# A change to a kernel

A Trainium2 kernel in raw Bass. Each change is traced through the code before it is run; then its result is given, and at the end why.

## The inputs

From the reference program:

~~~python
D_MODEL = 1024
BATCH = 1
SEQ = 512
DEPTH = 2
CHUNK = 64
N_META = 16
BLOCK_Q = 128
EPS = 1e-6
SB_HEADS = 8
SB_HEAD_DIM = D_MODEL // 16
SB_WIDTH = SB_HEADS * SB_HEAD_DIM
CONV_CH = D_MODEL // 2
CONV_K = 3
IN_COLS = 3 * SB_WIDTH + 3 * CONV_CH
POOL_WINDOWS = (2, 4, 8, 16)
POOL_CH = D_MODEL // len(POOL_WINDOWS)
PEER_HEADS = 8
PEER_NKEYS = 128
PEER_N = PEER_NKEYS * PEER_NKEYS
PEER_TOPK = 16
PEER_HALF = 128
PEER_TOKEN_BLOCK = 128
N_EVEN = (DEPTH + 1) // 2
N_ODD = DEPTH // 2
kernel_name = 'hybrid_stickbreak_conv_pool_peer_encoder'
_drawn_inputs = setup_inputs
def setup_inputs(seed: int = 0) -> dict:
    key = jax.random.key(seed)
    ks = jax.random.split(key, 16)
    f32 = jnp.float32
    nrm = lambda k, shape, scale: jax.random.normal(k, shape, f32) * scale
    gain = lambda k, shape: 1.0 + 0.02 * jax.random.normal(k, shape, f32)
    return {
        'x': nrm(ks[0], (BATCH, SEQ, D_MODEL), 1.0),
        'meta_tokens': nrm(ks[1], (N_META, D_MODEL), 1.0),
        'even_norm_g': gain(ks[2], (N_EVEN, D_MODEL)),
        'even_w_in': nrm(ks[3], (N_EVEN, D_MODEL, IN_COLS), D_MODEL ** -0.5),
        'even_q_norm_g': gain(ks[4], (N_EVEN, SB_HEAD_DIM)),
        'even_k_norm_g': gain(ks[5], (N_EVEN, SB_HEAD_DIM)),
        'even_conv_w': nrm(ks[6], (N_EVEN, CONV_K, CONV_CH), CONV_K ** -0.5),
        'even_w_out': nrm(ks[7], (N_EVEN, SB_WIDTH + CONV_CH, D_MODEL), (SB_WIDTH + CONV_CH) ** -0.5),
        'odd_norm_g': gain(ks[8], (N_ODD, D_MODEL)),
        'odd_pool_w': nrm(ks[9], (N_ODD, len(POOL_WINDOWS), POOL_CH, POOL_CH), POOL_CH ** -0.5),
        'odd_pool_scale': gain(ks[10], (N_ODD, D_MODEL)),
        'ffn_norm_g': gain(ks[11], (DEPTH, D_MODEL)),
        'peer_w_query': nrm(ks[12], (DEPTH, D_MODEL, PEER_HEADS * 2 * PEER_HALF), D_MODEL ** -0.5),
        'peer_sub_keys': nrm(ks[13], (DEPTH, 2, PEER_HEADS, PEER_NKEYS, PEER_HALF), PEER_HALF ** -0.5),
        'peer_u': nrm(ks[14], (DEPTH, PEER_N, D_MODEL), D_MODEL ** -0.5),
        'peer_v': nrm(ks[15], (DEPTH, PEER_N, D_MODEL), PEER_HEADS ** -0.5),
    }
def setup_inputs(seed=0):
    import zlib
    import numpy as np
    out = dict(_drawn_inputs(seed))
    spreads = {}
    factors = {'even_q_norm_g': 4.287,
     'even_k_norm_g': 3.897,
     'odd_norm_g': 10.816,
     'odd_pool_scale': 10.066,
     'ffn_norm_g': 2.998}
    for name, (base, spread) in spreads.items():
        noise = np.random.default_rng([zlib.crc32(name.encode()), seed]).standard_normal(out[name].shape)
        drawn = base * np.exp(spread * noise) if base else spread * noise
        out[name] = __import__('jax').numpy.asarray(drawn.astype(out[name].dtype))
    for name, factor in factors.items():
        out[name] = (out[name] * factor).astype(out[name].dtype)
    return out
~~~

## The kernel

This version passes the check below. Parts that the changes do not touch are left out, as marked.

~~~python
import itertools
import numpy as np
import concourse.bass as bass
from concourse import mybir
from contextlib import ExitStack
F32 = mybir.dt.float32
BF16 = mybir.dt.bfloat16
U32 = mybir.dt.uint32
ALU = mybir.AluOpType
ACT = mybir.ActivationFunctionType
AX = mybir.AxisListType
P = 128
D = 1024
KD = D // P
META = 16
SEQ = 512
XT = SEQ // P
TILES = XT + 1
HEADS = 8
DH = 64
# ... lines 21 to 26 left out
CHUNK = 16
TILE_CHUNKS = P // CHUNK
PAIRS = TILE_CHUNKS // 2
TILE_ROWS = TILE_CHUNKS * CHUNK
# ... lines 31 to 35 left out
RUN = CHUNK // 2
RUNS = TILE_ROWS // RUN
PARTS = 4
PART = D // PARTS
LISTS = 4
WINDOWS = (2, 4, 8, 16)
BIG = 1e30
GELU_A = 2 * 0.7978845608028654
GELU_B = GELU_A * 0.044715
class Steps:
    def __init__(self, eng, sem, base=0):
        self.eng, self.sem, self.base, self.n = eng, sem, base, 0
    def did(self, ins):
        ins.then_inc(self.sem, 1)
        self.n += 1
    def settle(self):
        self.eng.wait_ge(self.sem, self.base + self.n)
def wait(eng, sem, value):
    if not (isinstance(value, int) and value <= 0):
        eng.wait_ge(sem, value)
def apart(eng):
# ... lines 57 to 63 stand in the diff
class Place:
    def __init__(self, j, i):
        self.row = i if j is None else CHUNK + TILE_ROWS * j + i
        self.group = ORDER[self.row]
        before = [n for n in range(self.row) if ORDER[n] == self.group]
        self.uses = len(before)
        self.side = self.uses % 2
        self.dotted = before[-1] + 1 if self.uses > 0 else None
        self.summed = before[-2] + 1 if self.uses > 1 else None
def first_piece(job):
    return 0 if isinstance(job, int) and job == 0 else PAIRS * job - (PAIRS - 1)
def rows_of(tile):
    return META if tile == XT else P
def block_of(b):
    return slice(P * b, P * b + (META if b == XT else P))
def cols_of(tile):
    return slice(0, META) if tile == XT else slice(META + P * tile, META + P * tile + P)
def program(nc, x, x_T, x_cat, meta_tokens, mixer_small, even_w_in, even_w_out, odd_norm_g, odd_pool_w, odd_pool_scale, ffn_norm_g, peer_w_query,
            keys_T, peer_uv, peer_vu, out):
    ctx = ExitStack()
    mixer = ExitStack()
    with ctx:
# ... lines 86 to 96 left out
        psum = ctx.enter_context(nc.psum_tensor("psum", [P, 8, 512], F32))
# ... lines 98 to 194 left out
        FA, FB = psum[:, 6, :], psum[:, 7, :]
# ... lines 196 to 242 left out
        s_mix = sem("mixer_added")
# ... lines 244 to 252 left out
        s_hbT = sem("hbT_copied")
        s_hd = sem("hb_kept_for_dots")
        s_q_ps = sem("query_multiplied")
        s_q = sem("query_copied")
        s_qT_ps = sem("query_transposed")
        s_qT = sem("queryT_copied")
# ... lines 259 to 325 left out
        META_ROWS = hres[0:META, XT, :]
# ... lines 327 to 423 left out
        def expert_constants(pool):
# ... lines 425 to 452 left out
            assert c.n == SETUP_STEPS, c.n
        SETUP_STEPS = 4 + 3 + P // META + BLOCKS + 2
        def late_constants(pool):
# ... lines 456 to 458 left out
            assert c.n == CLEARED
        def band_of_window(pool, g):
# ... lines 461 to 474 left out
            assert c.n == BAND_STEPS, c.n
# ... lines 476 to 485 left out
        def mixer_tensor(pe):
# ... lines 487 to 530 left out
            def transpose_qk(h, par):
# ... lines 532 to 534 left out
                for i, src in enumerate((qs[par], ks[par])):
# ... lines 536 to 571 left out
            def attend(h, par):
                pe.wait_ge(s_v_in, h + 1)
                for segment, blocks in enumerate(((3, XT, 2), (1,), (0,))):
                    pe.wait_ge(s_w, 3 * h + segment + 1)
                    for b in blocks:
                        rows = rows_of(b)
                        last = nc.tensor.matmul(psum[0:DH, 4 * par, out_cols(b)], vs[par][0:rows, b, :],
                                                z_cols(wts, b)[0:rows, :], start=(b == 3), stop=True, skip_group_check=True)
# ... lines 580 to 614 left out
            head(HEADS - 2, 0)
            head(HEADS - 1, 1, more=False)
            pe.wait_ge(s_att, 2 * HEADS)
            pe.wait_ge(s_conv, 4)
            pe.wait_ge(s_wout, 16)
            pe.wait_ge(s_x[XT], 16)
            for c in range(4):
                nc.tensor.matmul(psum[32 * c:32 * c + META, 0, 0:256], ident[0:META, 0:META], META_ROWS[:, 256 * c:256 * c + 256],
                                 start=True, stop=False)
            for k in range(KD):
                for c in range(4):
                    last = nc.tensor.matmul(psum[32 * c:32 * c + META, 0, 0:256], catT[:, k, cols_of(XT)],
                                            w_out_sb[:, k, 256 * c:256 * c + 256], start=False, stop=(k == KD - 1))
                    if k == KD - 1:
                        last.then_inc(s_mproj, 1)
        PROJECTED = [XT] + list(range(XT))
        def late_bank(i):
            return psum[:, 3, :] if i in (4, 6) else LATE_BANK
        BANK_FREE = {4: 2, 5: 2, 6: 3, 7: 4, 8: 6, 9: 7}
        def project_tensor(pe, i):
            t, half = PROJECTED[i // 2], i % 2
# ... lines 636 to 652 stand in the diff
                pe.wait_ge(s_mix, BANK_FREE[i])
                nc.tensor.matmul(late_bank(i), ident[:, :], hres[:, t, c], start=True, stop=False)
                return
            ins = nc.tensor.matmul(late_bank(i), catT[:, k, cols_of(t)], w_out_sb[:, k, c], start=False, stop=(k == KD - 1))
            if k == KD - 1:
                ins.then_inc(s_proj, 1)
        def add_projected(dve, i):
            dve.wait_ge(s_proj, i - 1)
            t, c = PROJECTED[i // 2], slice(512 * (i % 2), 512 * (i % 2) + 512)
            dve.wait_ge(s_x[t], 16)
            v = hres[0:rows_of(t), t, c]
            nc.vector.tensor_tensor(v, v, psum[0:rows_of(t), i % 4, :], ALU.add).then_inc(s_mix, 1)
        def take_projected(act, i):
            act.wait_ge(s_proj, i - 1)
            t, half = PROJECTED[i // 2], i % 2
            nc.scalar.copy(hres[:, t, 512 * half:512 * half + 512], late_bank(i)).then_inc(s_mix, 1)
        def mixer_scalar(act):
            nc.scalar.preload_act_table_set("natural_log_exp_and_others")
            act.wait_ge(s_const, MIXER_CONSTANTS)
            a = Steps(act, s_act)
            for b in range(TILES):
# ... lines 674 to 708 left out
            def copy_qk(h, par):
                act.wait_ge(s_qkT_ps, h + 1)
                for i, (dst, gain) in enumerate(((qT[par], qg8), (kT[par], kg))):
# ... lines 712 to 734 left out
            def copy_out(h, par, block):
                act.wait_ge(s_av, h + 1)
                rows = slice(DH * par, DH * par + DH)
                nc.scalar.copy(catT[rows, block, META:META + SEQ], psum[0:DH, 4 * par, :]).then_inc(s_att, 1)
                nc.scalar.copy(catT[rows, block, 0:META], psum[0:DH, 4 * par + 1, 0:META]).then_inc(s_att, 1)
# ... lines 740 to 763 left out
        def mixer_vector(dve):
# ... lines 765 to 808 left out
            def scale_qk(h, par):
                if not (isinstance(h, int) and h < 2):
                    dve.wait_ge(s_qkT_ps, h - 1)
                for i, dst in enumerate((qs[par], ks[par])):
                    scale = rqk[:, :, bass.ds(h + HEADS * i, 1)].to_broadcast([P, TILES, DH])
                    nc.vector.tensor_tensor(dst[:, :, :], qkv[:, :, i, bass.ts(h, DH)], scale, ALU.mult).then_inc(s_qk_in, 1)
            def softplus(h, par):
                s = Steps(dve, s_soft, HEAD_STEPS * h)
                t = sp[par]
                for segment, logs in enumerate((6, 8, 9)):
# ... lines 819 to 844 left out
                assert s.n == HEAD_STEPS
# ... lines 846 to 879 left out
        def norm_scalar(act, job, n, src):
            wait(act, s_hb, job)
            if not (isinstance(job, int) and job < 2):
                act.wait_ge(s_qT_ps, first_piece(job) - 1)
            apart(act)
            nc.scalar.activation(squares[0:n, :], src, ACT.Square, accum_out=ss[0:n, 0:1]).then_inc(s_hsq, 1)
            act.wait_ge(s_hsq, 2 * job + 1)
            nc.scalar.activation(rstd[0:n, 0:1], ss[0:n, 0:1], ACT.Ln, scale=1.0 / D, bias=eps_col[0:n, :]).then_inc(s_hsq, 1)
            act.wait_ge(s_hsq, 2 * job + 2)
            nc.scalar.activation(rstd[0:n, 0:1], rstd[0:n, 0:1], ACT.Exp, scale=-0.5).then_inc(s_hguess, 1)
        def transposed_scalar(act, job, n):
            act.wait_ge(s_hbT_ps, job + 1)
            for half in range(2):
                nc.scalar.copy(hbT[:, 4 * half:4 * half + 4, 0:n],
                               (FA, FB)[half][:, 0:4 * n].rearrange("p (k n) -> p k n", k=4)).then_inc(s_hbT, 1)
        def norm_vector(dve, job, n, src, layer):
            dve.wait_ge(s_hguess, job + 1)
            newton(dve, Steps(dve, s_hnewton, (NEWTON + 1) * job), rstd[0:n, 0:1], ss[0:n, 0:1], D, rstd[0:n, 0:1], s_hnewton)
            dve.wait_ge(s_hnewton, (NEWTON + 1) * (job + 1))
            dve.wait_ge(s_ffng, 16 * (layer + 1))
            hb_free(dve, job)
            nc.vector.scalar_tensor_tensor(out=hb_of(job)[0:n, :], in0=src, scalar=rstd[0:n, 0:1], in1=ffn_g[0:n, :],
                                           op0=ALU.mult, op1=ALU.mult).then_inc(s_hb, 1)
            dve.wait_ge(s_hb, job + 1)
        def hb_free(dve, job):
            wait(dve, s_hbT_ps, job)
# ... lines 906 to 920 left out
        def fill_tensor(pe, f):
            job, b = f // RUNS + 1, f % BLOCKS
            pe.wait_ge(s_hb, job + 1)
            if f:
                pe.wait_ge(s_dot, CHUNK + RUN * (f - 1))
            else:
                pe.wait_ge(s_mix, 5)
            for half in range(2):
                c = slice(512 * half, 512 * half + 512)
                for g in range(BLOCKS):
                    nc.tensor.matmul(rows_for((f + 1) % 2)[BLOCK * g:BLOCK * g + BLOCK, c],
                                     ident[:, BLOCK * b:BLOCK * b + BLOCK], hb_of(job)[:, c],
                                     start=True, stop=True).then_inc(s_fill, 1)
        def start_tensor(pe, job, n, layer):
            pe.wait_ge(s_hb, job + 1)
            pe.wait_ge(s_keys, 16 * (layer + 1))
            pe.wait_ge(s_wq, 16 * KD * (layer + 1))
            if isinstance(job, int) and job == 2:
                pe.wait_ge(s_read, first_piece(2))
            elif not isinstance(job, int) or job > 2:
                pe.wait_ge(s_routed, first_piece(job) + 1)
            wait(pe, s_hbT, 2 * job)
            wait(pe, s_qT, first_piece(job))
            for k in range(KD):
                last = nc.tensor.transpose((FA, FB)[k // 4][:, n * (k % 4):n * (k % 4) + n], hb_of(job)[0:n, P * k:P * k + P],
                                           ident[0:n, 0:n])
            last.then_inc(s_hbT_ps, 1)
        def query_tensor(pe, piece, s, n, k0, k1, dst):
            for k in range(k0, k1):
                ins = nc.tensor.matmul(dst[0:n, :], hbT[:, k, 0:n], wq[:, k, bass.ts(s, 512)],
                                       start=(k == 0), stop=(k == KD - 1))
            if k1 == KD:
                ins.then_inc(s_q_ps, 1)
        def query_scalar(act, piece, n, src):
            act.wait_ge(s_q_ps, piece + 1)
            nc.scalar.copy(q_sb[0:n, :], src[0:n, :]).then_inc(s_q, 1)
        def queryT_tensor(pe, piece, n):
            pe.wait_ge(s_q, piece)
            apart(pe)
            for i in range(LISTS):
                last = nc.tensor.transpose(FB[:, n * i:n * i + n], q_sb[0:n, P * i:P * i + P], ident[0:n, 0:n])
            last.then_inc(s_qT_ps, 1)
        def queryT_scalar(act, piece, n):
            act.wait_ge(s_qT_ps, piece)
            nc.scalar.copy(q_T[:, :, 0:n], FB[:, 0:LISTS * n].rearrange("p (a n) -> p a n", a=LISTS)).then_inc(s_qT, 1)
        GROUPS = HEADS // 2
        def meta_queries_tensor(pe):
            pe.wait_ge(s_hbT, 2)
            for k in range(KD):
                for g in range(GROUPS):
                    last = nc.tensor.matmul(FA[32 * g:32 * g + 32, :], hbT[:, k, 0:32], wq[:, k, 512 * g:512 * g + 512],
# ... lines 972 to 975 left out
            for i in range(LISTS):
                last = nc.tensor.transpose(FB[:, P * i:P * i + P], q_sb[:, P * i:P * i + P], ident[:, :])
            last.then_inc(s_q_ps, 1)
        def meta_scores_tensor(pe):
            pe.wait_ge(s_qT, 1)
# ... lines 981 to 987 left out
        def meta_scalar(act):
            act.wait_ge(s_meta_q_ps, GROUPS)
            nc.scalar.copy(q_sb[:, :], FA).then_inc(s_meta_q, 1)
            act.wait_ge(s_q_ps, 1)
            nc.scalar.copy(q_T[:, :, :], FB.rearrange("p (a n) -> p a n", a=LISTS)).then_inc(s_qT, 1)
# ... lines 993 to 1010 left out
        def scores_tensor(pe, piece, s, n):
            pe.wait_ge(s_qT, piece + 1)
            for i in range(LISTS):
                lists = keysT[:, bass.ds(LISTS * s + i, 1), :].rearrange("p a k -> p (a k)")
                last = nc.tensor.matmul(FA[0:n, P * i:P * i + P], q_T[:, i, 0:n], lists, start=True, stop=True)
            last.then_inc(s_sc, 1)
        s_read = sem("key_scores_read")
# ... lines 1018 to 1022 left out
        def topk_stages(dve, piece, s, n, meta=False):
# ... lines 1024 to 1026 left out
            lists = [(LATE_BANK if meta else FA)[r, P * i:P * i + P] for i in range(LISTS)]
# ... lines 1028 to 1065 left out
            def lists_numbers():
                numbers8(sv, si, lists, works, s_read)
                dve.wait_ge(s_read, piece + 1)
# ... lines 1069 to 1096 left out
            def number():
# ... lines 1098 to 1102 left out
                assert c.n == TOPK_STEPS and e.n == 8, c.n
# ... lines 1104 to 1106 left out
        TOPK_STAGES = 13
# ... lines 1108 to 1117 left out
        def piece_exponentials(act, s):
            act.wait_ge(s_plog, s + 1)
            c = slice(2 * TOPK * s, 2 * TOPK * s + 2 * TOPK)
            nc.scalar.activation(soft[:, c], soft[:, c], ACT.Exp).then_inc(s_pexp, 1)
        def piece_gates(dve, s):
            h = slice(2 * s, 2 * s + 2)
            c = slice(2 * TOPK * s, 2 * TOPK * s + 2 * TOPK)
            s3 = soft[:, c].rearrange("p (h k) -> p h k", k=TOPK)
            dve.wait_ge(s_pexp, s + 1)
            t = Steps(dve, s_pstep, 3 * s)
            t.did(nc.vector.tensor_reduce(soft_sum[:, h], s3, AX.X, ALU.add))
            t.settle()
            t.did(nc.vector.reciprocal(soft_r[:, h], soft_sum[:, h]))
            t.settle()
            t.did(nc.vector.tensor_tensor(gateT[:, c].rearrange("p (h k) -> p h k", k=TOPK), s3,
                                          soft_r[:, h].unsqueeze(2).to_broadcast([P, 2, TOPK]), ALU.mult))
            t.settle()
# ... lines 1135 to 1164 left out
        def pool_norm_scalar(act, k, jobs, n, src):
            if k == 0:
                act.wait_ge(s_mtaken, PARTS)
            else:
                act.wait_ge(s_yadd, TAKEN * k)
            act.wait_ge(s_hb, jobs)
            act.wait_ge(s_qT_ps, first_piece(2) - 1 if isinstance(k, int) and k == 0 else first_piece(jobs) - 1)
            apart(act)
            nc.scalar.activation(squares[0:n, :], src, ACT.Square, accum_out=ss[0:n, 0:1]).then_inc(s_psq, 1)
            act.wait_ge(s_psq, 2 * k + 1)
            nc.scalar.activation(rstd[0:n, 0:1], ss[0:n, 0:1], ACT.Ln, scale=1.0 / D, bias=eps_col[0:n, :]).then_inc(s_psq, 1)
            act.wait_ge(s_psq, 2 * k + 2)
            nc.scalar.activation(rstd[0:n, 0:1], rstd[0:n, 0:1], ACT.Exp, scale=-0.5).then_inc(s_pguess, 1)
# ... lines 1178 to 1198 left out
        def pool_diff_tensor(pe, k, job, g):
# ... lines 1200 to 1205 left out
            for c in (2 * g, 2 * g + 1):
                dst = (FA, FB)[c // 4][:, P * (c % 4):P * (c % 4) + P]
# ... lines 1208 to 1211 left out
        def pool_mix_tensor(pe, k, g):
            if g == 0:
                pe.wait_ge(s_dT, 2 * k)
            for c in range(2):
                last = nc.tensor.matmul((FA, FB)[g // 2][:, 256 * (g % 2):256 * (g % 2) + 256], hbT[:, 2 * g + c, :],
# ... lines 1217 to 1219 left out
        def pool_scalar(act, k, job):
            act.wait_ge(s_dT_ps, k)
            for half in range(2):
                nc.scalar.copy(hbT[:, 4 * half:4 * half + 4, :],
                               (FA, FB)[half].rearrange("p (k n) -> p k n", k=4)).then_inc(s_dT, 1)
            nc.scalar.copy(prev[:, :], hb_of(job)).then_inc(s_prev, 1)
        def pool_vector(dve, k, dst, job):
            dve.wait_ge(s_py, k)
            dve.wait_ge(s_prev, k)
            for half in range(2):
                c = slice(512 * half, 512 * half + 512)
                nc.vector.tensor_tensor(hb_of(job)[:, c], (FA, FB)[half], pool_s[:, c], ALU.mult).then_inc(s_pmul, 1)
# ... lines 1232 to 1239 left out
        def gather_pool(pool, j, c, rows=range(CHUNK)):
            u = number(j, c)
            par = 0 if j is None else (1 + c) % 2
            if rows[0] == 0:
                pool.wait_ge(s_idx_u, staged(u))
            for i in rows:
# ... lines 1246 to 1254 left out
        def at_token(hooks, i):
            for at, step in hooks:
# ... lines 1257 to 1270 left out
        def meta_sums_tensor(pe, hooks):
            for i in range(CHUNK):
                at = Place(None, i)
                pe.wait_ge(s_ring[at.group], 16 * (at.uses + 1))
                pe.wait_ge(s_wcol, i + 1)
                for n in range(PARTS):
                    nc.tensor.matmul(meta_part(n), w_col[:, i % W_SLOTS, 0:META], v_cell(at)[:, part_cols(n)],
                                     start=False, stop=(i == CHUNK - 1), skip_group_check=True).then_inc(s_acc, 1)
                at_token(hooks, i)
        s_mtaken = sem("meta_sum_parts_taken")
        def open_meta_sum(pe):
            for n in range(PARTS):
                nc.tensor.matmul(meta_part(n), ident[0:META, 0:META], META_ROWS[:, part_cols(n)],
                                 start=True, stop=False, skip_group_check=True)
        def take_meta_sum(act):
            act.wait_ge(s_acc, PARTS * CHUNK)
            for n in range(PARTS):
                nc.scalar.copy(META_ROWS[:, part_cols(n)], meta_part(n)).then_inc(s_mtaken, 1)
        def open_block(pe, j, b):
# ... lines 1290 to 1293 left out
            for n in range(PARTS):
                nc.tensor.matmul(block_part(b, n), ident[:, block_rows(b)], tile_of(j % XT)[:, part_cols(n)],
                                 start=(b % 2 == 0), stop=False, skip_group_check=True)
        def sums_tensor(pe, j, c, hooks=()):
            for i in range(CHUNK):
                row = CHUNK * c + i
                b = row // RUN % BLOCKS
                if row < RUN * BLOCKS and row % RUN == 0:
                    open_block(pe, j, b)
                at = Place(j, row)
                pe.wait_ge(s_ring[at.group], 16 * (at.uses + 1))
                pe.wait_ge(s_wcol, CHUNK * number(j, c) + i + 1)
                last = row >= TILE_ROWS - RUN * BLOCKS and row % RUN == RUN - 1
# ... lines 1307 to 1309 left out
                at_token(hooks, i)
# ... lines 1311 to 1323 left out
        def stage_u(act, u, par):
            wait(act, s_dot, CHUNK * (u - 1))
# ... lines 1326 to 1331 left out
        def stage_gates(act, u, par):
            j, c = (u - 1) // TILE_CHUNKS, (u - 1) % TILE_CHUNKS
            if j == 0:
                act.wait_ge(s_pstep, 3 * (c // 2 + 1))
            else:
                act.wait_ge(s_gtab, j)
            if u > 2:
                act.wait_ge(s_gmul, QUADS * (u - 1))
            for cell, entry in staged_cells(u, gateT, gate_u[par]):
                nc.scalar.copy(cell, entry).then_inc(s_gate_u, 1)
        s_gmul = sem("gated_dots_ready")
        def columns_scalar(act, j, c, hooks=()):
            u = number(j, c)
            par = 0 if j is None else (1 + c) % 2
            for i in range(CHUNK):
                b, rows = batch(j, c, i)
                m, n = QUADS * u + b, len(rows)
                if i == rows[0]:
                    act.wait_ge(s_garg, m + 1)
                    wait(act, s_weight, m)
                    nc.scalar.activation(ge[:, 0:n], ga[:, 0:n], ACT.Exp, scale=-GELU_B).then_inc(s_gexp, 1)
                    act.wait_ge(s_weight, m + 1)
                wait(act, s_acc, PARTS * (CHUNK * u + i + 1 - W_SLOTS))
                base = fold if j is None else block_fold
                nc.scalar.activation(w_col[:, i % W_SLOTS, 0:base.shape[-1]], base[:, :], ACT.Copy,
                                     scale=weight[par][:, i:i + 1]).then_inc(s_wcol, 1)
                at_token(hooks, i)
        def closing(j, c):
            return j == LAST and c == TILE_CHUNKS - 1
        def batch(j, c, i):
            sizes = [2] * 7 + [1, 1] if closing(j, c) else [QUAD] * QUADS
            ends = list(itertools.accumulate(sizes))
            b = next(n for n, end in enumerate(ends) if i < end)
            return b, range(ends[b] - sizes[b], ends[b])
        def gelu_argument(dve, m, par, cols):
            x, n = dot[par][:, cols[0]:cols[-1] + 1], len(cols)
            c = Steps(dve, s_gelu, (GELU1 + GELU2) * m)
            wait(dve, s_gexp, m)
# ... lines 1370 to 1375 left out
        def gelu_weights(dve, u, m, par, cols):
            x, n = slice(cols[0], cols[-1] + 1), len(cols)
            c = Steps(dve, s_gelu, (GELU1 + GELU2) * m + GELU1)
            wait(dve, s_weight, m)
# ... lines 1380 to 1388 left out
            wait(dve, s_wcol, CHUNK * (u - 2) + cols[-1] + 1)
# ... lines 1390 to 1394 left out
        def dots_vector(dve, j, c, hooks=()):
            u = number(j, c)
            par = 0 if j is None else (1 + c) % 2
            for i in range(CHUNK):
# ... lines 1399 to 1402 left out
                if j is None:
                    rows = meta_rows.rearrange("p a b -> p (a b)")
                else:
                    f = (TILE_ROWS * j + CHUNK * c + i) // RUN
                    rows = rows_for((f + 1) % 2)
# ... lines 1408 to 1410 left out
                nc.vector.scalar_tensor_tensor(out=cell, in0=cell, scalar=1.0, in1=rows,
                                               op0=ALU.mult, op1=ALU.mult, accum_out=dot[par][:, i:i + 1]).then_inc(s_dot, 1)
                if i == rows_now[0] and i > 0 and i < CHUNK - 1:
                    gelu_weights(dve, u, m - 1, par, batch(j, c, i - 1)[1])
                elif i == 0 and j is not None:
                    gelu_weights(dve, u - 1, m - 1, 1 - par, range(CHUNK - QUAD, CHUNK))
                if i == rows_now[-1]:
                    dve.wait_ge(s_dot, CHUNK * u + i + 1)
                    gelu_argument(dve, m, par, rows_now)
                if closing(j, c) and len(rows_now) == 1:
                    gelu_weights(dve, u, m, par, rows_now)
                at_token(hooks, i)
        def tile_of(slot, n=P):
            return hres[0:n, bass.ds(slot, 1), :].rearrange("p a d -> p (a d)")
        LAST = 2 * XT - 1
        FILL_AHEAD = 12
        TAKE_AT = 4
        def rows_for(half):
            return hd[:, bass.ds(half, 1), :].rearrange("p a d -> p (a d)")
        def of_chunk(hooks, c):
            return [(at - CHUNK * c, f) for at, f in hooks if CHUNK * c <= at < CHUNK * c + CHUNK]
        TOOK, TURNED, TURN_TOOK, SCORE, SORT = 3, 4, 7, 8, 15
        QUERIED = (7, 27, 47, 67)
        def routing_tensor(pe, job, queried=QUERIED, first=0):
# ... lines 1435 to 1457 stand in the diff
            hooks = []
            for n, at in enumerate(queried):
                s = first + n
                stages = topk_stages(dve, first_piece(job) + s, s, P)
                hooks += [(at + SORT + i, stages[i]) for i in range(TOPK_STAGES)]
                if done is not None:
                    hooks += [(at + SORT + TOPK_STAGES, lambda s=s: done(dve, s))]
            return hooks
        def tables_hooks(dve, job, layer, at):
            return [(at, lambda: logits_vector(dve, job, P)), (at + 3, lambda: gates_vector(dve, job, P)),
                    (at + 4, lambda: tables_vector(dve, job, P, layer))]
        def start_stages_tensor(pe, job, k, at=88):
            if k is None:
                return [(at + 10, lambda: start_tensor(pe, job, P, 0))]
            return ([(at + 4 + g, lambda g=g: pool_diff_tensor(pe, k, job, g)) for g in range(4)] +
                    [(at + 12 + g, lambda g=g: pool_mix_tensor(pe, k, g)) for g in range(4)] +
                    [(at + 26, lambda: start_tensor(pe, job, P, 1))])
        def start_stages_scalar(act, job, k, src, at=88):
            def norm():
                if k is not None:
                    act.wait_ge(s_padd, k)
                norm_scalar(act, job, P, src)
            if k is None:
                return [(at, norm), (at + 14, lambda: transposed_scalar(act, job, P))]
            return [(at, lambda: pool_norm_scalar(act, k, job, P, src)), (at + 11, lambda: pool_scalar(act, k, job)),
                    (at + 22, norm), (at + 30, lambda: transposed_scalar(act, job, P))]
        def start_stages_vector(dve, job, k, src, at=88):
            if k is None:
                return [(at + 16, lambda: norm_vector(dve, job, P, src, 0))]
            return [(at + 8, lambda: pool_norm_vector(dve, k, P, src, job)), (at + 23, lambda: pool_vector(dve, k, src, job)),
# ... lines 1488 to 1494 stand in the diff
        def _(sp_):
            mixer_sync(sp_)
            gain_sync(sp_, 0)
            wq_sync(sp_, 0, 0, WQ_EARLY)
            wq_sync(sp_, 0, WQ_EARLY, KD)
            keys_sync(sp_, 0)
            odd_weights_sync(sp_)
            meta_prev_sync(sp_)
            wq_sync(sp_, 1, 0, KD)
            keys_sync(sp_, 1)
            gain_sync(sp_, 1)
            for t in range(XT - 1):
                sp_.wait_ge(s_yadd, TAKEN * (XT + t + 1))
                sp_.dma_start(out[0, P * t:P * t + P, :], hres[:, t, :]).then_inc(s_out, 16)
            for pair in range(2):
                n = P // 2
                sp_.wait_ge(s_yadd, TAKEN * LAST + TAKEN // 2 * (pair + 1))
                sp_.dma_start(out[0, P * (XT - 1) + n * pair:P * (XT - 1) + n * pair + n, :],
                              hres[n * pair:n * pair + n, XT - 1, :]).then_inc(s_out, 16)
            sp_.wait_ge(s_out, 16 * (XT + 1))
        @block.gpsimd
        def _(pool):
            n = mixer_constants(pool)
            assert n == MIXER_CONSTANTS
# ... lines 1519 to 1521 left out
            def tile(j):
                for c in range(TILE_CHUNKS):
                    if j == 0 and c == EARLY_TILE_ROWS // CHUNK:
                        rows = EARLY_TILE_ROWS % CHUNK
                        gather_pool(pool, j, c, range(rows))
                        late_constants(pool)
                        gather_pool(pool, j, c, range(rows, CHUNK))
                    else:
                        gather_pool(pool, j, c)
                    if j == 1 and c < len(WINDOWS):
                        band_of_window(pool, c)
            for j in range(LAST + 1):
                tile(j)
        @block.scalar
        def _(act):
            mixer_scalar(act)
            act.wait_ge(s_mproj, 4)
            for c in range(4):
                nc.scalar.copy(META_ROWS[:, 256 * c:256 * c + 256], psum[32 * c:32 * c + META, 0, 0:256]).then_inc(s_mmix, 1)
            act.wait_ge(s_mmix, 4)
            norm_scalar(act, 0, META, META_ROWS)
            transposed_scalar(act, 0, META)
            keep_scalar(act)
            meta_scalar(act)
            act.wait_ge(s_mix, 2)
            norm_scalar(act, 1, P, tile_of(0))
            transposed_scalar(act, 1, P)
            def first_query(s):
                query_scalar(act, first_piece(1) + s, P, (LATE_BANK, QUERY_BANK)[s])
                queryT_scalar(act, first_piece(1) + s, P)
            tail_scalar(act, 0, P, 2)
            act.wait_ge(s_idx, 1)
            stage_u(act, 0, 0)
# ... lines 1555 to 1560 stand in the diff
            def tile(j, hooks, more=True):
                if j == 0:
                    take_meta_sum(act)
                else:
                    hooks = list(hooks) + [(TAKE_AT, lambda: take_blocks(act, nc.scalar.copy, j - 1, 1))]
                hooks = list(hooks) + [(TILE_ROWS - 2 * RUN + TAKE_AT, lambda: take_blocks(act, nc.scalar.copy, j, 0))]
                for c in range(TILE_CHUNKS):
                    stage = []
                    if more or c < TILE_CHUNKS - 1:
                        def next_indices(c=c):
                            if c == TILE_CHUNKS - 1:
                                act.wait_ge(s_idx, j + 2)
                            if isinstance(j, int) and j == 0 and c % 2 and c < TILE_CHUNKS - 1:
                                act.wait_ge(s_piece, (c + 1) // 2 + 1)
                            stage_u(act, number(j, c) + 1, c % 2)
                        stage = [(0, next_indices),
                                 (8, lambda c=c: stage_gates(act, number(j, c) + 1, c % 2))]
                    columns_scalar(act, j, c, stage + of_chunk(hooks, c))
            def iteration(j, start=()):
# ... lines 1580 to 1594 stand in the diff
            iteration(1, start_stages_scalar(act, 4, None, tile_of(3)))
            iteration(2, start_stages_scalar(act, 5, 1, tile_of(0)))
            for j in range(3, LAST - 1):
                iteration(j, start_stages_scalar(act, j + 3, j - 1, tile_of(j - 2)))
            iteration(LAST - 1)
            tile(LAST, (), more=False)
            take_blocks(act, nc.scalar.copy, LAST, 1, (0, 1))
        @block.vector
        def _(dve):
            mixer_vector(dve)
            dve.wait_ge(s_iota, 1)
            nc.vector.memset(tv[:, :, :], 0.0).then_inc(s_routed, 1)
            dve.wait_ge(s_routed, 1)
            dve.wait_ge(s_mmix, 4)
            norm_vector(dve, 0, META, META_ROWS, 0)
            add_projected(dve, 2)
            for i, stage in enumerate(topk_stages(dve, 0, 0, P, meta=True)):
                if i == 7:
                    add_projected(dve, 3)
                if i == 10:
                    norm_vector(dve, 1, P, tile_of(0), 0)
                stage()
            logits_vector(dve, 0, P, 2)
            meta_indices_vector(dve)
            gates_vector(dve, 0, P, 2)
            def tile(j, hooks):
                for c in range(TILE_CHUNKS):
                    dots_vector(dve, j, c, of_chunk(hooks, c))
            def iteration(j, layer, start=()):
                tile(j, routing_vector(dve, j + 2) + tables_hooks(dve, j + 2, layer, 96) + list(start))
            dve.wait_ge(s_meta_rows, 1)
            first = topk_stages(dve, first_piece(1), 0, P)
            second = topk_stages(dve, first_piece(1) + 1, 1, P)
            early = ([(i // 2, first[i]) for i in range(TOPK_STAGES)] + [(7, lambda: piece_indices(dve, 0))] +
                     [(SECOND_SORT + i, second[i]) for i in range(TOPK_STAGES)] +
                     [(SECOND_SORT + TOPK_STAGES, lambda: piece_indices(dve, 1))] +
# ... lines 1631 to 1637 stand in the diff
                 start_stages_vector(dve, 3, None, tile_of(2), FIRST_START) + [(122, lambda: fold_gain_vector(dve))])
            iteration(1, 0, start_stages_vector(dve, 4, None, tile_of(3)))
            iteration(2, 0, start_stages_vector(dve, 5, 1, tile_of(0)))
            for j in range(3, LAST - 1):
                iteration(j, 1, start_stages_vector(dve, j + 3, j - 1, tile_of(j - 2)))
            iteration(LAST - 1, 1)
            tile(LAST, ())
            take_blocks(dve, nc.vector.tensor_copy, LAST, 1, (2, 3))
        @block.tensor
        def _(pe):
            mixer_tensor(pe)
            project_tensor(pe, 2)
            start_tensor(pe, 0, META, 0)
            meta_queries_tensor(pe)
            meta_scores_tensor(pe)
            project_tensor(pe, 3)
            meta_rows_tensor(pe)
            project_tensor(pe, 4)
            start_tensor(pe, 1, P, 0)
            pe.wait_ge(s_routed, 2)
            meta_select_tensor(pe, top_i, META_IDX, s_midx)
            pe.wait_ge(s_hbT, 4)
            def first_query(s):
                query_tensor(pe, first_piece(1) + s, s, P, 0, KD, (LATE_BANK, QUERY_BANK)[s])
                if s == 0:
                    pe.wait_ge(s_gate, 1)
                    meta_select_tensor(pe, soft, META_GATE, s_gateT)
                queryT_tensor(pe, first_piece(1) + s, P)
                pe.wait_ge(s_read, first_piece(1) + s)
                scores_tensor(pe, first_piece(1) + s, s, P)
            first_query(0)
# ... lines 1669 to 1674 stand in the diff
                for c in range(TILE_CHUNKS):
                    sums_tensor(pe, j, c, of_chunk(hooks, c))
            def iteration(j, start=()):
                tile(j, routing_tensor(pe, j + 2) + list(start))
# ... lines 1679 to 1690 stand in the diff
            for j in range(3, LAST - 1):
                iteration(j, start_stages_tensor(pe, j + 3, j - 1))
            iteration(LAST - 1)
            tile(LAST, ())
_INS = ["x", "x_T", "x_cat", "meta_tokens", "mixer_small", "even_w_in", "even_w_out",
        "odd_norm_g", "odd_pool_w", "odd_pool_scale", "ffn_norm_g", "peer_w_query", "keys_T", "peer_uv", "peer_vu"]
def kernel(**inputs):
    import concourse.bacc as bacc
    from concourse.bass_utils import run_bass_kernel_spmd
    nc = bacc.Bacc("TRN2", target_bir_lowering=False, num_devices=1, dynamic_dma_scratch_size=4096)
    arrays, args = {}, []
    inputs = dict(inputs)
    keys = np.asarray(inputs["peer_sub_keys"])
    inputs["keys_T"] = keys.transpose(0, 4, 2, 1, 3).reshape(2, P, 2 * HEADS, NKEYS)
    inputs["x_cat"] = np.concatenate([inputs["meta_tokens"], inputs["x"][0]])
    inputs["x_T"] = inputs["x_cat"].T
    inputs["mixer_small"] = np.concatenate(
        [np.asarray(inputs["even_norm_g"][0]).reshape(KD, P).T] +
        [np.tile(np.asarray(inputs[name][0]), P // DH)[:, None] for name in ("even_q_norm_g", "even_k_norm_g")] +
        [np.asarray(inputs["even_conv_w"][0]).reshape(3, 4, P).transpose(2, 0, 1).reshape(P, 12)], axis=1)
# ... lines 1711 to 1720 left out
~~~

## The check

Each version is built for the chip and then run in the instruction-level simulator with its race detector on. The run must end, and the outputs must be finite and agree with the reference within bounds. A version can fail by a data race, a semaphore race, a deadlock, NaN or inf, wrong values, a read of memory that it has not written, or a refusal by the build. The simulator fills memory that was never written with NaN and refuses most reads of bytes that still belong to an earlier tile.

## Change 1, to the kernel above

~~~diff
--- before.py
+++ after.py
@@ -57,7 +57,7 @@
     eng.nop(nofuse=True)
 GROUPS_EARLY, GROUPS_LATE = 4, 2
 RING = GROUPS_EARLY + GROUPS_LATE
-EARLY_TILE_ROWS = 24
+EARLY_TILE_ROWS = 20
 EARLY_ROWS = CHUNK + EARLY_TILE_ROWS
 ORDER = ([n % GROUPS_EARLY for n in range(EARLY_ROWS)] +
          [(GROUPS_EARLY + n) % RING for n in range(2 * XT * TILE_ROWS - EARLY_TILE_ROWS)])
@@ -636,17 +636,17 @@
             c = slice(512 * half, 512 * half + 512)
             dst = psum[0:rows_of(t), i, :] if i < 4 else late_bank(i)
             if i >= 4:
-                pe.wait_ge(s_mix, max(i - 3, 2))
+                pe.wait_ge(s_mix, BANK_FREE[i])
                 pe.wait_ge(s_read, 1)
+                wait(pe, s_q, 1 if i == 5 else 0)
                 pe.wait_ge(s_x[t], 16)
                 nc.tensor.matmul(dst, ident[:, :], hres[:, t, c], start=True, stop=False)
             for k in range(KD):
                 last = nc.tensor.matmul(dst, catT[:, k, cols_of(t)], w_out_sb[:, k, c], start=(i < 4 and k == 0), stop=(k == KD - 1))
             last.then_inc(s_proj, 1)
         PRODUCT_STEPS = 1 + KD
-        PRODUCTS_EARLY = 2 * (CHUNK - 1)
         def project_step(pe, n):
-            i, k = 5 + n // PRODUCT_STEPS, n % PRODUCT_STEPS - 1
+            i, k = 6 + n // PRODUCT_STEPS, n % PRODUCT_STEPS - 1
             t, half = PROJECTED[i // 2], i % 2
             c = slice(512 * half, 512 * half + 512)
             if k < 0:
@@ -1435,23 +1435,26 @@
             def query(p, s, k):
                 def step():
                     if k == 0:
-                        pe.wait_ge(s_read, p)
                         pe.wait_ge(s_hbT, 2 * job + 2)
-                    query_tensor(pe, p, s, P, k, k + 1, FA)
+                        pe.wait_ge(s_qT, p)
+                    query_tensor(pe, p, s, P, k, k + 1, FB)
                 return step
+            def score(p, s):
+                pe.wait_ge(s_read, p)
+                scores_tensor(pe, p, s, P)
             hooks = []
             for n, at in enumerate(queried):
                 s = first + n
                 p = first_piece(job) + s
                 hooks += [(at + 1 - KD + k, query(p, s, k)) for k in range(KD)]
                 hooks += [(at + TURNED, lambda p=p: queryT_tensor(pe, p, P)),
-                          (at + SCORE, lambda p=p, s=s: scores_tensor(pe, p, s, P))]
+                          (at + SCORE, lambda p=p, s=s: score(p, s))]
             return hooks
         def routing_scalar(act, job, queried=QUERIED, first=0):
             hooks = []
             for n, at in enumerate(queried):
                 p = first_piece(job) + first + n
-                hooks += [(at + TOOK, lambda p=p: query_scalar(act, p, P, FA)),
+                hooks += [(at + TOOK, lambda p=p: query_scalar(act, p, P, FB)),
                           (at + TURN_TOOK, lambda p=p: queryT_scalar(act, p, P))]
             return hooks
         def routing_vector(dve, job, queried=QUERIED, first=0, done=None):
@@ -1488,7 +1491,7 @@
                     (at + 30, lambda: norm_vector(dve, job, P, src, 1))]
         META_QUERIED = (13, 29)
         SECOND_SORT = 8
-        FIRST_QUERIED = (34, 49, 64, 79)
+        FIRST_QUERIED = (36, 50, 64, 78)
         FIRST_START = 92
         block = ctx.enter_context(nc.Block())
         @block.sync
@@ -1555,6 +1558,7 @@
             first_query(0)
             take_projected(act, 4)
             first_query(1)
+            take_projected(act, 5)
             def first_indices():
                 act.wait_ge(s_piece, 1)
                 stage_u(act, 1, 1)
@@ -1580,15 +1584,15 @@
                 tile(j, routing_scalar(act, j + 2) + [(94, lambda: tail_scalar(act, j + 2, P))] + list(start))
             act.wait_ge(s_setup, SETUP_STEPS)
             early = routing_scalar(act, 1, META_QUERIED, 2)
-            columns_scalar(act, None, 0, [(4, first_indices), (5, lambda: piece_exponentials(act, 0)), (5, lambda: take_projected(act, 5)),
-                                          (9, lambda: take_projected(act, 6)), (12, lambda: stage_gates(act, 1, 1)),
-                                          (13, lambda: take_projected(act, 7))] +
+            columns_scalar(act, None, 0, [(4, first_indices), (5, lambda: piece_exponentials(act, 0)),
+                                          (5, lambda: take_projected(act, 6)), (10, lambda: take_projected(act, 7)),
+                                          (12, lambda: stage_gates(act, 1, 1))] +
                            of_chunk(early, 0))
             tile(0, [(at - CHUNK, f) for at, f in early if at >= CHUNK] +
-                 [(5, lambda: take_projected(act, 8)), (15, lambda: take_projected(act, 9)),
-                  (4, lambda: piece_exponentials(act, 1)), (19, lambda: norm_scalar(act, 2, P, tile_of(1))),
-                  (24, lambda: piece_exponentials(act, 2)), (24, lambda: transposed_scalar(act, 2, P)),
-                  (28, lambda: pool_norm_scalar(act, 0, 3, META, META_ROWS)),
+                 [(4, lambda: take_projected(act, 8)), (14, lambda: take_projected(act, 9)),
+                  (4, lambda: piece_exponentials(act, 1)), (22, lambda: norm_scalar(act, 2, P, tile_of(1))),
+                  (24, lambda: piece_exponentials(act, 2)), (28, lambda: transposed_scalar(act, 2, P)),
+                  (30, lambda: pool_norm_scalar(act, 0, 3, META, META_ROWS)),
                   (40, lambda: piece_exponentials(act, 3))] +
                  routing_scalar(act, 2, FIRST_QUERIED) + [(104, lambda: tail_scalar(act, 2, P))] +
                  start_stages_scalar(act, 3, None, tile_of(2), FIRST_START))
@@ -1631,7 +1635,7 @@
                      routing_vector(dve, 1, META_QUERIED, 2, piece_indices))
             dots_vector(dve, None, 0, [(0, lambda: meta_gates_vector(dve))] + of_chunk(early, 0) + [(11, lambda: piece_gates(dve, 0))])
             tile(0, [(at - CHUNK, f) for at, f in early if at >= CHUNK] +
-                 [(9, lambda: piece_gates(dve, 1)), (26, lambda: norm_vector(dve, 2, P, tile_of(1), 0)),
+                 [(9, lambda: piece_gates(dve, 1)), (28, lambda: norm_vector(dve, 2, P, tile_of(1), 0)),
                   (32, lambda: piece_gates(dve, 2)), (37, lambda: pool_norm_vector(dve, 0, META, META_ROWS)),
                   (47, lambda: piece_gates(dve, 3))] +
                  routing_vector(dve, 2, FIRST_QUERIED) + tables_hooks(dve, 2, 0, 107) +
@@ -1669,6 +1673,7 @@
             pe.wait_ge(s_idx, 1)
             pe.wait_ge(s_mgate, 1)
             first_query(1)
+            project_tensor(pe, 5)
             def tile(j, hooks):
                 hooks = list(hooks) + [(RUN * g - FILL_AHEAD, lambda g=g: fill_tensor(pe, RUNS * j + g))
                                        for g in range(2, RUNS + 2 if j < LAST else RUNS)]
@@ -1679,12 +1684,14 @@
             pe.wait_ge(s_setup, SETUP_STEPS)
             open_meta_sum(pe)
             early = routing_tensor(pe, 1, META_QUERIED, 2)
-            products = [(n // 2 if n < 3 * PRODUCT_STEPS else n // 2 + 1, lambda n=n: project_step(pe, n)) for n in range(PRODUCTS_EARLY)]
-            late = ([(n - PRODUCTS_EARLY, lambda n=n: project_step(pe, n)) for n in range(PRODUCTS_EARLY, 4 * PRODUCT_STEPS)] +
-                    [(6 + n, lambda n=n: project_step(pe, 4 * PRODUCT_STEPS + n)) for n in range(PRODUCT_STEPS)])
-            meta_sums_tensor(pe, products + [(10, lambda: fill_tensor(pe, 0)),
+            rows = ([n // 2 for n in range(16)] + [8, 9] + [11, 12, 13, 14, 15] +
+                    [CHUNK + n for n in range(4)] + [CHUNK + 5 + n for n in range(PRODUCT_STEPS)])
+            assert len(rows) == 4 * PRODUCT_STEPS
+            products = [(row, lambda n=n: project_step(pe, n)) for n, row in enumerate(rows)]
+            meta_sums_tensor(pe, of_chunk(products, 0) + [(8, lambda: fill_tensor(pe, 0)),
                                              (CHUNK + RUN - FILL_AHEAD, lambda: fill_tensor(pe, 1))] + of_chunk(early, 0))
-            tile(0, [(at - CHUNK, f) for at, f in early if at >= CHUNK] + late + [(14, lambda: pe.wait_ge(s_mix, 2 * XT)), (21, lambda: start_tensor(pe, 2, P, 0))] +
+            tile(0, [(at - CHUNK, f) for at, f in early if at >= CHUNK] + [(at - CHUNK, f) for at, f in products if at >= CHUNK] +
+                 [(15, lambda: pe.wait_ge(s_mix, 2 * XT)), (25, lambda: start_tensor(pe, 2, P, 0))] +
                  routing_tensor(pe, 2, FIRST_QUERIED) + start_stages_tensor(pe, 3, None, FIRST_START))
             iteration(1, start_stages_tensor(pe, 4, None))
             iteration(2, start_stages_tensor(pe, 5, 1))
~~~

### Trace

1. The diff, hunk by hunk.
 - `EARLY_TILE_ROWS` 24 to 20: `EARLY_ROWS` 40 to 36, `ORDER`, the rows gathered before `late_constants`.
 - `project_tensor`: for i >= 4 the wait becomes `BANK_FREE[i]`; i == 5 also waits `s_q` >= 1.
 - `project_step`: i starts at 6, so 4 products of 9 steps.
 - `routing_tensor`: queries go to FB (bank 7) instead of FA (bank 6); waits `s_qT` >= p at k == 0; `s_read` moves to the score step.
 - `routing_scalar`: the copy reads FB.
 - `FIRST_QUERIED` becomes (36, 50, 64, 78).
 - Scalar: `take_projected(5)` follows `first_query(1)`; hooks for 6 to 9 and job 2's norm move.
 - Vector: `norm_vector` of job 2 moves from 26 to 28.
 - Tensor: `project_tensor(pe, 5)` follows `first_query(1)`; `rows` schedules products; fill 0 goes from 10 to 8; start of job 2 from 21 to 25.

2. ORDER's length. The first part has 36 entries and the second 2*4*128 - 20 = 1004, total 1040 = 16 + 1024, one per row. Rows 0..35 use groups n % 4; row 36 starts at group 4. `Place` derives uses, side, dotted and summed from ORDER, so the counts follow. In `tile(0)` of gpsimd, 20 // 16 = 1 and 20 % 16 = 4, so chunk 1 gathers rows 0..3, runs `late_constants`, then rows 4..15. Groups 4 and 5 are first used at row 16+20 = 36, exactly after `late_constants`. Before, 24 % 16 = 8 played the same part. Consistent.

3. Does delaying or advancing `late_constants` cross memory still used by the mixer? Its lines are left out, and so are the waits in it. `late_constants` increments to CLEARED; consumers are not shown. Gathers into groups 4 and 5 come from code that derives the waits from `Place`. No printed line fixes a row of 24 elsewhere.

4. Product 5 on its new place. `late_bank(5)` is LATE_BANK; `late_bank(4)` and 6 are bank 3; 7, 8, 9 are LATE_BANK by the printed function. BANK_FREE: 4:2, 5:2, 6:3, 7:4, 8:6, 9:7. s_mix counts one per product in the order 2, 3, 4, ...: product i done gives i - 1. Product 6 in bank 3 needs product 4 taken: s_mix >= 3, given. Product 7 in LATE_BANK needs 5 taken: 4, given. Product 8 needs 7 taken: 6, given. Product 9 needs 8 taken: 7, given. Product 5 needs LATE_BANK free of the first query: `first_query(0)` writes LATE_BANK and `query_scalar` reads it, incrementing `s_q` at the end. `wait(pe, s_q, 1)` covers piece first_piece(1) + 0 = 0*... first_piece(1) = 8... PAIRS is 4: 4*1 - 3 = 1. So piece 1's copy waits `s_q_ps` >= 2 and raises `s_q`.

5. Is s_q >= 1 then the copy of piece 1? The meta job increments `s_meta_q`, `s_q_ps` and `s_qT`, but `meta_scalar` does not increment `s_q` in its printed lines. `queryT_tensor` waits `s_q` >= piece, so piece 1 waits 1: `s_q` counts from piece 1. So 1 means piece 1's LATE_BANK has been read. The meta score lists in LATE_BANK are covered by `s_read` >= 1. PE order puts product 5 after both first queries. Closed.

6. Queues around product 5. PE: query(0), queryT, scores, query(1), queryT, scores, then product 5. Scalar: `first_query(0)`, take 4, `first_query(1)`, take 5. `first_query(1)` on PE waits `s_read` >= first_piece(1) + 1 = 2 before its scores, which needs the vector engine to read piece 1's scores. Vector runs `first` in the hooks at i // 2 of `early`, starting with dot 0. Those dots need `s_meta_rows` and gathered rows and `stage_u` inputs. Is there a cycle, since scalar's take 5 now precedes `tail_scalar(act, 0, P, 2)`, `stage_u(act, 0, 0)` and `columns_scalar`?

7. The scalar order by the diff context: lines `tail_scalar(act, 0, P, 2)`, `act.wait_ge(s_idx, 1)`, `stage_u(act, 0, 0)`, then `first_query(0)`, take 4, `first_query(1)`, take 5, then columns. So the stage for the meta chunk precedes. Take 5 waits `s_proj` >= 4: product 5 on PE. PE reaches product 5 after scores of piece 2, which need `s_read` >= 2, raised in the vector's `first[..]`. Vector needs for that: stage 0's read comes at `early` rows 0..; `dots_vector` row 0 and the next few. `lists_numbers` is stage index 0 or so; i // 2 = 0 or 1 puts it at row 0 or 1, after dots 0 and 1.

8. What do dots 0 and 1 need? Line ranges 1399 to 1402 are left out; they hold the ring wait. In dots_vector, at rows_now[-1] (QUAD rows, QUAD = 16/QUADS) `gelu_argument` waits `s_gexp` m = 0, skipped for m = 0. At row 4 (if QUAD = 4) `gelu_weights(m=0)` waits an exponential by the scalar's columns; that lies after take 5. `s_read` for piece 1 is raised at row 0 or 1, so before it. The `meta_gates_vector` hook at row 0 is before; `pe.wait_ge(s_mgate, 1)` already stood before `first_query(1)`. Then product 5 needs `s_x` and `s_mix` >= 2 from vector adds, earlier. No cycle: scalar waits PE, PE waits vector row 0 or 1, vector waits gathers and PE steps before `first_query(1)`. If the read sat in the second stage, row 0 too (1 // 2 = 0). Closed.

9. Product 6 and later in the meta sums. rows: 0,0,1,1,...,7,7 (16), 8, 9 (18), 11..15 (23), 16..19 (27), 21..29 (36). The length is 16+2+5+4+9 = 36, matching 4*9. Product 6 is steps 0..8, rows 0..4; product 7 is steps 9..17, rows 4..9; product 8 is steps 18..26, rows 11..19; product 9 rows 21..29, tile rows 5..13. Hook position: `at_token` runs after row i's matmuls.

10. Scalar: take 6 after column 5; take 7 after column 10; take 8 at tile row 4 (global 20); take 9 at tile row 14 (30). PE row i needs `s_wcol` >= i + 1. Product 6 ends after PE row 4, needing column 4, made before take 6. Product 7 begins at row 4 (step 9, 9 // 2 = 4), waiting s_mix >= 4 = take 5, done. It ends after row 9, needing column 9; take 7 after column 10. Product 8 first step after row 11 waits 6 = take 7, after column 10. It ends at row 19, take 8 after column 20. Product 9 starts after row 21, waits 7 = take 8. Ends row 29; take 9 after 30. Columns ahead wait `s_acc` on i + 1 - W_SLOTS, which PE provides while i stays within W_SLOTS. For take 7 at column 10, PE needs only rows up to 9. Sound.

11. fill 0 at row 8: it waits `s_mix` >= 5, job 1's `hb` (`s_hb` >= 2). s_mix 5 = take 6, after column 5: available. Where do fills write? `hd`'s rows via `rows_for`, which from `nc.tensor.matmul` must be PSUM. Fill 0 uses `rows_for(1)`, fill 1 `rows_for(0)`. Why 5? Take 6 frees bank 3, so a half of `hd` holds bank 3 plausibly. Which half does LATE_BANK belong to? The declaration is left out.

12. Fill 0 at row 8 against product 7 in LATE_BANK (rows 4..9): it now sits inside product 7, and product 7, 8 and 9 live in LATE_BANK until row 29. Before, fill 0 came at row 10 while products 7 to 9 continued too, with fill 1 at 16 + 8 - 12 = 12. In both versions LATE_BANK is live through tile rows, so it must be outside `hd`. Fill 0 and fill 1 both precede products 8 and 9, so neither half can contain LATE_BANK in a passing base version. The dots still read the meta rows. Fill 1 waits `s_dot` 16.

13. QUERY_BANK: `first_query(1)` writes it before all fills, and its copy finishes before take 5 on the in-order scalar engine with `s_q` seen by `queryT_tensor`. The meta sums and fills come after on PE. The early routing at META_QUERIED = (13, 29) uses FB now.

14. Routing in FB. Query k = 0 at 13 + 1 - 8 = 6, through 13; `query_scalar` at 16; transposes into FB at 17; copy at 20; scores into FA at 21. FB before the query holds the previous transposes, read by `queryT_scalar`, incrementing `s_qT` per piece; `s_qT` >= p covers pieces 0..p-1. The transposes overwrite FB after `s_q` >= p: `queryT_tensor` waits `s_q` >= piece, which means pieces 1..p copied. Scores go to FA after `s_read` >= p. Each access is covered.

15. FA now keeps scores while FB is queried. `start_tensor` writes both FA and FB for job 2: waits `s_read` >= first_piece(2) = 5 and `s_qT` >= 5, `s_hbT` 4. Pieces 1..4 read gives 5. At PE row 25: last early score at 29 + 8 = 37 global = tile 21. Its read: vector at 29 + 15 + 1 = 45 global = tile 29, stage 1. PE at row 25 therefore waits for the vector's tile row 29. Does the vector at 28 or 29 wait PE beyond 25?

16. Vector tile row 28 needs fills: f = 28 // 8 = 3, issued by PE hook at 8*3 - 12 = 12, before 25. `rows_for` for fill 3. Vector needs gathers: rings freed by PE sums. Row index 44 global; a group with 6 groups and 2 sides: the summed use is two uses back, at most 12 rows behind = 32 global = tile row 16; even with `dotted` that is vector itself. At the group's boundary (early rows mod 4): row 44's group: ORDER[44] = (4 + 8) % 6 = 0; uses of 0: 0,4,...,32, then 36 is group 4, 37 group 5, 38 group 0, 44 group 0. Summed = 32 + 1, below 25+16. Fine. Vector's gelu at row 28 needs `s_gexp` and `s_wcol` from scalar: `wait(s_wcol, 16(u-2) + ...)`, two chunks back. Scalar at 28 must not wait past PE 25.

17. Scalar: column 28 waits `s_acc` and `s_weight`. `norm_scalar(2)` now at 22: it waits `s_hb` 2 and `s_qT_ps` >= first_piece(2) - 1 = 4, raised by the queryT of piece 4 at global 33 = tile 17 on PE. `first_piece(1)+3` = 4; fine, before row 25. It reads tile_of(1), written by takes 4 and 5: XT, 0, 0, 1, 1: PROJECTED[2] = tile 1 for i = 4, 5; both precede on scalar. tile_of(0) is i = 2, 3. PE has waited for their `s_mix` counts before it raises `s_qT_ps` to 4, so that wait orders them.

18. The squeeze: `transposed_scalar(2)` at 28 waits `s_hbT_ps` >= 3, from PE's `start_tensor` at 25. That waits `s_hb` >= 3, vector norm at 28, and `s_read` >= 5 at vector row 29. `hooks` order at row 28: norm_vector is listed after the early list; the early list's `read` at 45 - 16 = 29 runs in the next row's `at_token`. Vector at row 28 needs columns? Gelu weights at 28 (batch start) for batch rows 24..27 need exponentials by scalar at column 24, i == rows[0]. At vector row 28, `dot` is computed, `gelu_weights(m-1)` waits the exponential for batch 24..27, which scalar issues at column 24, before its block at 28. The scalar at columns 24..27 needs weights m of batch 24, produced by the vector at row 28 `gelu_weights` itself, before the hooks. Scalar column 28 itself waits `s_garg` for batch 28..31, which the vector makes after dot 31, then exp at column 28, then `s_weight` which the vector makes at row 32.

19. So scalar column 28 needs vector row 32, past its row 28 and 29 hooks; of scalar, those hooks need nothing past its norm at 22. PE at 25 waits for vector row 28 and 29 hooks: yes available. Vector rows 29..32 need gathers and fills up to f = 4 (row 32), issued on PE at hook row 20, before 25. Gathers for tile rows up to 32 = global 48: group (4+12) % 6 = 4; earlier uses 36, 42; summed row 36 + 1 = 37, PE tile 21. Fine. Fill at row 32 waits `s_dot`. PE then proceeds at 25 without needing row 28 of scalar. Closed.

20. Column W_SLOTS: scalar at 28 vs PE at 25 stalled on vector rows 28 and 29, which need scalar columns 24 to 27? Only their exponential, whose column 24 waits `s_acc` for row 25+16-W_SLOTS, below PE's position. PE stall at 25 happens after its own row 25, so 26 rows summed. Fine.

21. `transposed_scalar` then reads FA, FB after the transposes; the first query of job 2 at 36 + 1 - 8 = 29 waits `s_hbT` >= 6, raised at scalar row 28. PE row 29 hook: `query` to FB. `wait s_qT` >= p = 5. Scalar at 28 precedes. Fine. `pool_norm_scalar(0)` at 30: waits `s_mtaken`, `s_hb` >= 3, `s_qT_ps` >= 4: met. Writes `ss` and `rstd` after norm 2's vector use: `s_hb` >= 3 is it. Vector 37 follows.

22. Routing job 2: queries 36, 50, 64, 78. Score at 44, read at 51 on vector; next query (50) starts at PE 43 into FB, waiting `s_qT` >= 6, from scalar at 36 + 7 = 43. PE row 43 hook waits scalar row 43: query step k = 0 sits at row 43, queryT_scalar hook at scalar column 43, which waits transposes at PE 40. Column 43 needs PE only through W_SLOTS. Fine. TopK stages: sort 51..63, next 65..77, 79..91, 93..105; tables hooks at 107. No overlap of `works`. Last score at 86, `start` of job 3 at 102.

23. Start of job 3 at 102 waits `s_routed` >= first_piece(3) + 1 = 10 and PE 102 needs vector stages of piece 8, which begin at 93; the routed count marks pieces' ends, perhaps at 105. The vector's row 105 needs PE for fills: f = 13, hook at 92, for sums about 12 rows back of gathers, 93, and for the last score at 86. Before, 79 + 15 + 12 = 106. Scalar row 106 transposes wait. Fine.

24. `hb` lifetimes: fill at hooks use `hb_of(1)`. `norm_vector(2)` at 28 has `hb_free` unchanged, its remaining lines left out. Fill of f < 16 uses job 1, up to PE row 116. `hb_of` alternates by unseen code; the base passed with 26. `hb_free`'s wait `s_hbT_ps` >= 2 unaffected.

25. The wait `s_mix` >= 8 at PE tile row 15: take 9 gives 8, after column 14. tile rows of 2, 3 opened at later jobs; meta sums `open_meta_sum` banks unaffected. `piece_exponentials(2)` at 24 on scalar now sits after norm 22; transposed at 28 was 24. `s_plog` 3 comes at vector early hook 13 + 15 + 13 = 41 global = tile 25; scalar column 24 hook waits vector 25? Vector 25 needs nothing of scalar beyond row 20's exponential, issued at scalar column 20 before the hook. `gelu_weights` at row 24 needs the exponential of column 20. Fine; unchanged.

26. Weighing. No step found an unordered access, an unmet wait or a wrong operand. The riskiest new access is product 5's write into LATE_BANK right after the first query; `wait(pe, s_q, 1 if i == 5 else 0)` closes it, beside `BANK_FREE` for products 6 to 9. FB's reuse closes on `pe.wait_ge(s_qT, p)`. The residue is in left-out lines on gathers and `hb`. The forecast is a pass.

Verdict before the run: it passes the check (chance of passing: 77 in 100).

### Result

The version passed the check. It also gave the right result on a Trainium2 chip.

## Why change 1 passed

A near version failed with a data race:

~~~text
PsumBankConflict: PSUM bank conflict (core 0): PE WRITE(psum) and the earlier Activation READ(psum) both use PSUM bank 7, partitions 0-31, and nothing orders them: the earlier instruction is Activation instruction #380 and engine PE is only synchronized with Activation instructions through #379.
Prior Instruction I-7202 : ACT TensorCopy wait:S[query_transposed]>=5 out=[dt.float32@q_T_set:[[512, 128], [1, 512]]] in=[dt.float32@psum_set+3584:[[4096, 128], [1, 512]]]  update:S[queryT_copied]++1
[cut]
~~~

From that version to this one:

~~~diff
--- before.py
+++ after.py
@@ -1437,4 +1437,5 @@
                     if k == 0:
                         pe.wait_ge(s_hbT, 2 * job + 2)
+                        pe.wait_ge(s_qT, p)
                     query_tensor(pe, p, s, P, k, k + 1, FB)
                 return step
~~~

The place most easily broken is bank 7. Queries now accumulate in `FB`, which `queryT_tensor` also fills and `queryT_scalar` reads. The line that keeps it right is `pe.wait_ge(s_qT, p)`, the only line added to the near version.

There the simulator reported a PE write against an Activation read of bank 7, in an instruction waiting `S[query_transposed]>=5` and updating `queryT_copied`. That is `queryT_scalar` of piece 5, `first_piece(2)`. The printed part of the message does not name the PE instruction; the added wait, which stands only before a query, and the schedule point to piece 6's first product. With `FIRST_QUERIED` at 36 and 50, piece 5 is copied at scalar row 36 + 7 = 43, and piece 6's first product stands at PE row 50 + 1 - 8 = 43. Piece 5's scores, whose `pe.wait_ge(s_qT, piece + 1)` would have ordered the pair, come at row 44. With `META_QUERIED` (13, 29) the score at 21 precedes the next query at 22.

`s_qT` counts one meta copy and pieces 1 to 5, so `s_qT >= 6` means piece 5 has been read. The rule is in the message and the PSUM page of the Trainium skill: two engines may not use one bank and quadrant unordered. The near version was not run on a chip.

The trace in hindsight. Step 22 decided it, with step 14: the query at PE row 43 waits `s_qT` >= 6 from scalar row 43.

False steps:
- 6: take 5 does not precede `tail_scalar(act, 0, P, 2)` and `stage_u(act, 0, 0)`. Both stand before `first_query(0)`, as step 7 says; of the three only `columns_scalar` comes after take 5.
- 12: "Fill 0 and fill 1 both precede products 8 and 9". This holds in the base, where product 8 starts at row 14, but not after the change: product 8 starts at row 11 and fill 1 stands at row 12.
- 19: "PE tile 21". Count 37 is reached after global row 36, tile row 20.
- 24: "up to PE row 116". The last fill of job 1, f = 15, stands at 8 * 15 - 12 = 108; f = 16 at 116 uses job 2.

Steps 3, 7, 8, 11, 18 and 24 rested on left-out lines or guesses (`late_constants`, the stage that raises `s_read`, QUAD, the bank layout of `hd`, `hb_free`). For this run the pass settles the doubts about `late_constants`, the fills against LATE_BANK and `hb`.

To carry over. When a change moves an accumulation into a PSUM bank that another engine still reads, check for each pair of successive pieces, with their actual spacing, whether a wait on that reader stands before the first write; a later step's wait does not protect an overlapped one.
